# Transformer block with dilated attention, retention, squared-ReLU MLP and gated embedding

A Trainium2 kernel in Tile, and a series of changes to it. Each change is traced through the code, then its result is given.

The kernel runs one block on 512 tokens of width 1024, with the GEMMs' fp32 operands split into hi and lo float32r parts and each GEMM product formed by three TensorE matmuls in `mm3`. Weights stream through three `raw` tiles and are split into `whi` and `wlo` tiles, four slots each, while a queue driven by `later`, `tick` and `force` decides where transposes, softmax and other side work are emitted between matmuls. The first GEMM is a wave that interleaves normalising a token tile, splitting a weight unit and multiplying the pairs that are ready. Attention, retention, the gated mix, the MLP and the final gate follow; their GEMMs accumulate in `psg` banks, and `psa` banks serve transposes and small products. Semaphores and slots come from the scheduler's dependency tracking; in the wave, chosen scalar instructions are also pinned to program order.

## The inputs

The reference program's inputs, by name, type and shape:

~~~text
x: float32 [1, 512, 1024]
p: float32 [1, 1, 512, 256]
w_in: float32 [1, 1024, 9728]
b_gate: float32 [1, 2048]
g_mix: float32 [1, 1024]
q_gain: float32 [1, 3, 128]
k_gain: float32 [1, 3, 128]
ret_gn: float32 [1, 1024]
w_ret_out: float32 [1, 1024, 1024]
w_att_out: float32 [1, 512, 1024]
w_o: float32 [1, 1024, 1024]
g_mlp: float32 [1, 1024]
w_up: float32 [1, 1024, 4096]
w_down: float32 [1, 4096, 1024]
g_ple: float32 [1, 1024]
w_ple_proj: float32 [1, 256, 1024]
w_ple_gate: float32 [1, 1024, 1024]
~~~

## The kernel

This version passes the check below.

~~~python
from contextlib import ExitStack
import numpy as np
import concourse.bacc as bacc
import concourse.bass as bass
import concourse.tile as tile
from concourse import mybir
from concourse.bass_utils import run_bass_kernel_spmd
from concourse.masks import make_identity
F32 = mybir.dt.float32
F32R = mybir.dt.float32r
AF = mybir.ActivationFunctionType
ALU = mybir.AluOpType
AX = mybir.AxisListType
P = 128
S = 512
D = 1024
NT = S // P
KD = D // P
DFF = 4 * D
NF = DFF // 512
H = 4
HD = 128
NG = 3
DIL = 4
EPS = 1e-6
SCALE = HD ** -0.5
NEG = -3.0e38
WARM = 12
RQ, RK, RV, RG = 0, 512, 1024, 2048
AQ, AK, AV = 3072, 4608, 6144
GR, GA = 7680, 8704
def shape_constants():
    f = np.float32
    pos = np.arange(S, dtype=f)
    lin = np.arange(64, dtype=f) * f(1 / 63)
    ret = (1 / (10000.0 ** lin.astype(np.float64)).astype(f)).astype(f)
    rope = np.power(10000.0, (-np.arange(0, HD, 2, dtype=f) / f(HD)).astype(np.float64)).astype(f)
    cst = np.zeros((2, S, 2, HD), f)
    for n, fr in enumerate((rope, ret)):
        ang = (pos[:, None] * fr[None]).astype(np.float64)
        c, s = np.cos(ang).astype(f), np.sin(ang).astype(f)
        cst[n, :, 0] = np.concatenate([c, c], 1)
        cst[n, :, 1] = np.concatenate([-s, s], 1)
    i, j = np.arange(P)[:, None], np.arange(P)[None]
    mask = np.full((P, 4 * P), NEG, f)
    mask[:, 0:P][j >= i] = 0.0
    mask[:, P : 2 * P][j <= i] = 0.0
    mask[:, 2 * P : 3 * P][j <= i] = 0.0
    mask[:, 3 * P :][(j <= i) & ((i - j) % 4 == 0)] = 0.0
    log_g = np.log1p(-np.exp2(-5.0 - np.arange(H, dtype=np.float64)))
    d = np.arange(S)[None] - np.arange(P)[:, None]
    dec = np.exp(log_g[:, None, None] * np.maximum(d, 0)[None]) * (HD ** -0.5)
    dec = np.where(d[None] >= 0, dec, 0.0).astype(f)
    return {"c_rot": cst.reshape(2 * S, 2 * HD), "c_mask": mask, "c_dec": dec}
def R(ap):
    return ap.bitcast(F32R)
class Block:
    def __init__(self, ctx, tc, a):
        self.tc, self.nc, self.a = tc, tc.nc, a
        pool = lambda n, b, **k: ctx.enter_context(tc.tile_pool(name=n, bufs=b, **k))
        self.const = pool("const", 1)
        self.wraw = pool("wraw", 3)
        self.wsp = pool("wsp", 4)
        self.bigp = pool("bigp", 16)
        self.tmpp = pool("tmpp", 12)
        self.tabp = pool("tabp", 4)
        self.sm = pool("sm", 8)
        self.psg = pool("psg", 4, space=bass.MemoryType.PSUM)
        self.psa = pool("psa", 4, space=bass.MemoryType.PSUM)
        self.dram = pool("dram", 1, space=bass.MemoryType.DRAM)
        self.n = 0
        self.ev = 0
        self.clock = 0
        self.queue = []
        self.done = set()
        self.pinned = False
        self.plan, self.raws, self.loaded, self.used = [], [], [], 0
    def later(self, lag, fn, key=None):
        self.queue.append((self.clock + lag, fn, key))
    def pop(self, i):
        _, fn, key = self.queue.pop(i)
        fn()
        if key is not None:
            self.done.add(key)
    def tick(self):
        self.clock += 1
        for i, (ready, _, _) in enumerate(self.queue):
            if ready <= self.clock:
                self.pop(i)
                return
    def force(self, key):
        while key not in self.done:
            self.pop(0)
    def nm(self, s):
        self.n += 1
        return f"{s}{self.n}"
    def big(self, s="b"):
        return self.bigp.tile([P, 4, 512], F32, tag="big", name=self.nm(s))
    def tmp(self, s="t"):
        return self.tmpp.tile([P, 512], F32, tag="tmp", name=self.nm(s))
    def small(self, w, s="s"):
        return self.sm.tile([P, w], F32, tag=f"sm{w}", name=self.nm(s))
    def bank(self, s="pa"):
        return self.psa.tile([P, 512], F32, tag="psa", name=self.nm(s))
    def gbank(self, s="pg"):
        return self.psg.tile([P, 512], F32, tag="psg", name=self.nm(s))
    def evac(self, out, in_):
        self.ev ^= 1
        if self.ev:
            self.nc.scalar.activation(out, in_, AF.Copy)
        else:
            self.nc.vector.tensor_copy(out, in_)
    AHEAD = 2
    def plan_rows(self, w, c0, nk, r0=0):
        for u in range(nk // 2):
            self.plan.append((w[r0 + 256 * u : r0 + 256 * (u + 1), c0 : c0 + 512], 2 * u if w is self.w_in else None))
    def plan_cols(self, w, c0, nk):
        for u in range(nk // 4):
            self.plan.append((w[512 * u : 512 * (u + 1), c0 : c0 + 256], 4 * u if w is self.w_in else None))
    def fetch(self, n):
        while len(self.raws) < min(len(self.plan), n):
            src, g0 = self.plan[len(self.raws)]
            raw = self.wraw.tile([P, 1024], F32, tag="raw", name=self.nm("raw"))
            k = src.shape[0] // P
            raw = raw.rearrange("p (k n) -> p k n", k=k)
            self.nc.sync.dma_start(raw, src.rearrange("(k p) n -> p k n", p=P))
            self.raws.append((raw, g0))
    def ahead(self, n):
        while len(self.loaded) < min(len(self.plan), self.used + n):
            self.fetch(len(self.loaded) + 1)
            self.loaded.append(self.split_unit(*self.raws[len(self.loaded)]))
    def units(self, n):
        self.ahead(n + (0 if self.pinned else self.AHEAD))
        out = self.loaded[self.used : self.used + n]
        self.used += n
        return out
    def split_unit(self, raw, g0):
        nc = self.nc
        k = raw.shape[1]
        hi = self.wsp.tile([P, 1024], F32, tag="whi", name=self.nm("whi")).rearrange("p (k n) -> p k n", k=k)
        lo = self.wsp.tile([P, 1024], F32, tag="wlo", name=self.nm("wlo")).rearrange("p (k n) -> p k n", k=k)
        if g0 is None:
            nc.scalar.activation(R(hi), raw, AF.Copy)
            nc.vector.tensor_tensor(R(lo), raw, hi, op=ALU.subtract)
        else:
            for i in range(k):
                g = self.gcol[:, g0 + i : g0 + i + 1]
                self.pin(nc.scalar.activation(R(hi[:, i]), raw[:, i], AF.Copy, scale=g))
                nc.vector.scalar_tensor_tensor(R(lo[:, i]), raw[:, i], g, hi[:, i], op0=ALU.mult, op1=ALU.subtract)
        return R(hi), R(lo)
    def mm3(self, ps, sh, sl, mh, ml, first, last):
        t = self.nc.tensor
        t.matmul(ps, sh, mh, start=first, stop=False)
        t.matmul(ps, sh, ml, start=False, stop=False)
        t.matmul(ps, sl, mh, start=False, stop=last)
    def rows_gemm(self, act, nk, consume, perm=False, group=2, need=None, wave=None):
        banks = [None] * NT
        nu = nk // 2
        if wave is not None:
            us = []
            def part(t, u):
                if u == 0:
                    banks[t] = self.gbank()
                wh, wl = us[u]
                for k in range(2):
                    kk = 2 * u + k
                    sh, sl = self.stat(act, kk, t, perm)
                    self.mm3(banks[t], sh, sl, wh[:, k], wl[:, k], kk == 0, kk == nk - 1)
                if u == nu - 1:
                    consume(t, banks[t])
            for m in range(NT):
                self.pinned = True
                wave(m)
                us += self.units(1)
                if m < NT - 1:
                    for t in range(m):
                        part(t, m)
                self.force(("h", m, 1))
                if m < NT - 1:
                    for u in range(m + 1):
                        part(m, u)
                self.pinned = False
            for t in range(NT - 1):
                part(t, NT - 1)
                part(NT - 1, t)
                self.ahead(t + 1)
            part(NT - 1, NT - 1)
            return
        for u0 in range(0, nu, group):
            us = self.units(min(group, nu - u0))
            for t in range(NT):
                if need is not None:
                    need(t)
                if u0 == 0:
                    banks[t] = self.gbank()
                for u, (wh, wl) in enumerate(us):
                    for k in range(2):
                        kk = 2 * (u0 + u) + k
                        sh, sl = self.stat(act, kk, t, perm)
                        self.mm3(banks[t], sh, sl, wh[:, k], wl[:, k], kk == 0, kk == nk - 1)
                    if u0 + u < nu - 1:
                        self.tick()
                if u0 + len(us) == nu:
                    consume(t, banks[t])
                    self.tick()
    def stat(self, act, k, t, perm):
        out = []
        for part in act:
            c = part[k // 4][:, k % 4]
            out.append(R(c.rearrange("p (l r) -> p r l", r=DIL)[:, t] if perm else c[:, t * P : (t + 1) * P]))
        return out
    def cols_gemm(self, act, nk, consume):
        banks = [self.gbank(), self.gbank()]
        nu = nk // 4
        us = self.units(nu)
        for n in range(2):
            for u, (wh, wl) in enumerate(us):
                for k in range(4):
                    kk = 4 * u + k
                    c = slice(n * P, (n + 1) * P)
                    self.mm3(banks[n], wh[:, k, c], wl[:, k, c],
                             R(act[0][kk // 4][:, kk % 4]), R(act[1][kk // 4][:, kk % 4]),
                             kk == 0, kk == nk - 1)
                    if kk == nk - 1:
                        consume(n, banks[n])
                    if k % 2:
                        self.tick()
    def pin(self, ins):
        if self.pinned:
            self.tc.keep_in_program_order(ins)
    def rstd(self, ss, w, count):
        v, r = self.small(w, "v"), self.small(w, "r")
        self.nc.vector.tensor_scalar(v, ss, 1.0 / count, EPS, op0=ALU.mult, op1=ALU.add)
        self.nc.gpsimd.tensor_tensor(r, v, self.mhalf[:, :w], op=ALU.pow)
        return r
    def split_T(self, src, t, gcol, c, dst):
        nc = self.nc
        for part in src:
            n = part.shape[1] // P
            ps = self.bank("pt")
            for k in range(n):
                nc.tensor.transpose(ps[:, k * P : (k + 1) * P], part[:, k * P : (k + 1) * P], self.ident)
            for k in range(n):
                if gcol is None:
                    break
                i, o = ps[:, k * P : (k + 1) * P], slice(t * P, (t + 1) * P)
                kk = c + k
                g = gcol(kk)
                hi, lo = dst[0][kk // 4][:, kk % 4, o], dst[1][kk // 4][:, kk % 4, o]
                nc.scalar.activation(R(hi), i, AF.Copy, scale=g)
                nc.vector.scalar_tensor_tensor(R(lo), i, g, hi, op0=ALU.mult, op1=ALU.subtract)
            if gcol is None:
                pv = ps.rearrange("p (k t) -> p k t", k=4)
                hi, lo = (d[c // 4][:, :, t * P : (t + 1) * P] for d in dst)
                self.pin(nc.scalar.activation(R(hi), pv, AF.Copy))
                nc.vector.tensor_tensor(R(lo), pv, hi, op=ALU.subtract)
            c += n
    def norm_T(self, x, t, goff, dst, key, lag):
        nc = self.nc
        ss = self.small(2, "ss")
        for h in range(2):
            j = self.tmp("j")
            self.pin(nc.scalar.activation(j, x[:, h * 512 : (h + 1) * 512], AF.Square, accum_out=ss[:, h : h + 1]))
        s1 = self.small(1, "s1")
        nc.vector.tensor_tensor(s1, ss[:, 0:1], ss[:, 1:2], op=ALU.add)
        r = self.rstd(s1, 1, D)
        for h in range(2):
            y = self.tmp("y")
            nc.vector.tensor_scalar(y, x[:, h * 512 : (h + 1) * 512], r, None, op0=ALU.mult)
            gain = None if goff is None else lambda k: self.gcol[:, goff + k : goff + k + 1]
            self.later(lag, lambda y=y, h=h: self.split_T([y], t, gain, 4 * h, dst), (key, t, h))
    def new_act(self, nbig, s):
        return ([self.big(s + "h") for _ in range(nbig)], [self.big(s + "l") for _ in range(nbig)])
    def setup(self):
        nc, a = self.nc, self.a
        rows = self.const.tile([48, P], F32, name="rows")
        names = ("g_mix", "ret_gn", "g_mlp", "g_ple", "b_gate")
        def row_loads(ns):
            for n in ns:
                o, k = 8 * names.index(n), a[n].shape[1] // P
                nc.sync.dma_start(rows[o : o + k], a[n][0].rearrange("(k p) -> k p", p=P))
        row_loads(names[:1])
        self.x_tiles = []
        xb = [self.big("x") for _ in range(2)]
        for t in range(NT):
            v = xb[t // 2].rearrange("p (t c) n -> p t (c n)", t=2)[:, t % 2]
            for h in range(2):
                c = slice(h * 512, (h + 1) * 512)
                nc.sync.dma_start(v[:, c], a["x"][0, t * P : (t + 1) * P, c])
            self.fetch(min(t + 1, 3))
            self.x_tiles.append(v)
        self.ident = self.const.tile([P, P], F32, name="ident")
        make_identity(nc, self.ident)
        warm = self.tmp("warm")
        nc.vector.memset(warm, 0.0)
        wb, wps = warm.bitcast(mybir.dt.bfloat16), self.bank("warm")
        for _ in range(WARM):
            nc.tensor.matmul(wps, wb[:, :P], wb[:, :512], start=True, stop=True)
        self.mhalf = self.const.tile([P, H], F32, name="mhalf")
        nc.gpsimd.memset(self.mhalf, -0.5)
        self.gcol = self.const.tile([P, 48], F32, name="gcol")
        def turn(lo, hi):
            ps = self.bank()
            nc.tensor.transpose(ps[:, lo:hi], rows[lo:hi], self.ident[lo:hi, lo:hi])
            nc.vector.tensor_copy(self.gcol[:, lo:hi], ps[:, lo:hi])
        turn(0, 8)
        row_loads(names[1:])
        self.turn_rows = lambda: turn(0, 48)
        self.rot_c = self.big("rotc")
        rc = self.rot_c.rearrange("p (s u) (v e) -> p s (u v) e", s=2, v=2)
        for s in range(2):
            nc.sync.dma_start(rc[:, s], a["c_rot"][s * S : (s + 1) * S].rearrange("(t p) e -> p t e", p=P))
        self.rc = rc
        mg = self.big("mg")
        self.mask = mg[:, 0]
        nc.sync.dma_start(self.mask, a["c_mask"])
        gv = mg.rearrange("p a b -> p (a b)")[:, 512:].rearrange("p (n w) -> p n w", n=4)
        for n, name in enumerate(("q_gain", "k_gain")):
            g = a[name][0]
            nc.sync.dma_start(gv[:, 2 * n], bass.AP(tensor=g.tensor, offset=g.offset, ap=[[0, P], [1, NG * HD]]))
            for half in range(2):
                nc.sync.dma_start(
                    gv[:, 2 * n + 1].rearrange("p (g e) -> p g e", g=NG)[:, :, half * 64 : half * 64 + 64],
                    bass.AP(tensor=g.tensor, offset=g.offset + 64 * (1 - half), ap=[[0, P], [HD, NG], [1, 64]]))
        self.gains = gv
    def rotate(self, zn, C, Sn):
        nc = self.nc
        t1, t2, o = self.tmp("ro"), self.tmp("ro"), self.tmp("ro")
        v4 = lambda ap: ap.rearrange("p (h e) -> p h e", h=H)
        bc = lambda ap, w: ap.unsqueeze(1).to_broadcast([P, H, w])
        nc.gpsimd.tensor_tensor(v4(t1), v4(zn), bc(C, HD), op=ALU.mult)
        for half in range(2):
            o0, i0 = half * 64, 64 - half * 64
            nc.vector.tensor_tensor(v4(t2)[:, :, o0 : o0 + 64], v4(zn)[:, :, i0 : i0 + 64],
                                    bc(Sn[:, o0 : o0 + 64], 64), op=ALU.mult)
        nc.vector.tensor_tensor(o, t1, t2, op=ALU.add)
        return o
    def heads_T(self, rots, perm, lag):
        out = self.big("hT")
        def head(h):
            ps = self.bank("ph")
            for t in range(NT):
                self.nc.tensor.transpose(ps[:, t * P : (t + 1) * P], rots[t][:, h * HD : (h + 1) * HD], self.ident)
            if perm:
                self.evac(out[:, h].rearrange("p (r l) -> p r l", r=DIL), ps.rearrange("p (l r) -> p r l", r=DIL))
            else:
                self.evac(out[:, h], ps)
        for h in range(H):
            self.later(lag, lambda h=h: head(h))
        return out
    def tables(self, g, n):
        C = self.tabp.tile([P, NT, HD], F32, tag="tab", name=self.nm("C"))
        Sn = self.tabp.tile([P, NT, HD], F32, tag="tab", name=self.nm("S"))
        for o, part, gi in ((C, 0, 2 * n), (Sn, 1, 2 * n + 1)):
            ins = self.nc.gpsimd.tensor_tensor(
                o, self.rc[:, 0, :, part * HD : (part + 1) * HD],
                self.gains[:, gi, g * HD : (g + 1) * HD].unsqueeze(1).to_broadcast([P, NT, HD]), op=ALU.mult)
            if g == 0:
                self.tc.keep_in_program_order(ins)
        return C, Sn
    def att_proj(self, g, n, **kw):
        nc = self.nc
        tabs = [] if kw else [self.tables(g, n)]
        rots = []
        def consume(t, ps):
            ss = self.small(H, "ss")
            j = self.tmp("j")
            for h in range(H):
                c = slice(h * HD, (h + 1) * HD)
                nc.scalar.activation(j[:, c], ps[:, c], AF.Square, accum_out=ss[:, h : h + 1])
            r = self.rstd(ss, H, HD)
            zn = self.tmp("zn")
            nc.vector.tensor_tensor(zn.rearrange("p (h e) -> p h e", h=H), ps.rearrange("p (h e) -> p h e", h=H),
                                    r.unsqueeze(2).to_broadcast([P, H, HD]), op=ALU.mult)
            if not tabs:
                tabs.append(self.tables(g, n))
            C, Sn = tabs[0]
            rots.append(self.rotate(zn, C[:, t], Sn[:, t]))
        self.rows_gemm(self.hT, KD, consume, **kw)
        return self.heads_T(rots, g > 0, 8)
    def v_proj(self, perm):
        v = self.big("v")
        self.rows_gemm(self.hT, KD, lambda t, ps: self.evac(v[:, t], ps), perm=perm)
        return v
    def softmax(self, sc, w, nh, mask, m, l):
        nc = self.nc
        s, e = self.tmp("sm"), self.tmp("se")
        sv = s[:, : nh * w].rearrange("p (h e) -> p h e", h=nh)
        nc.vector.tensor_tensor(sv, sc[:, : nh * w].rearrange("p (h e) -> p h e", h=nh),
                                mask.unsqueeze(1).to_broadcast([P, nh, w]), op=ALU.add)
        nc.vector.tensor_reduce(m, sv, axis=AX.X, op=ALU.max)
        nb = self.small(nh, "nb")
        nc.vector.tensor_scalar(nb, m, -SCALE, None, op0=ALU.mult)
        for h in range(nh):
            c = slice(h * w, (h + 1) * w)
            nc.scalar.activation(e[:, c], s[:, c], AF.Exp, bias=nb[:, h : h + 1], scale=SCALE,
                                 accum_out=l[:, h : h + 1])
        return e
    def transpose4(self, e):
        ps = self.bank("pe")
        for k in range(4):
            self.nc.tensor.transpose(ps[:, k * P : (k + 1) * P], e[:, k * P : (k + 1) * P], self.ident)
        pT = self.tmp("pT")
        self.evac(pT, ps)
        return pT
    def attention(self, g, **kw):
        nc = self.nc
        qT = self.att_proj(g, 0, **kw)
        if g == 0:
            self.later(4, self.turn_rows)
        kT = self.att_proj(g, 1)
        v = self.v_proj(g > 0)
        oT = self.big("oT")
        st = self.const.tile([P, NT, 2, H], F32, name=f"st{g}")
        def scores(r):
            m, l = st[:, r, 0], st[:, r, 1]
            rs = slice(r * P, (r + 1) * P)
            es, pTs = [], []
            wide = g == 0 and r > 0
            if not wide:
                sc = self.bank("sc")
                for h in range(H):
                    nc.tensor.matmul(sc[:, h * P : (h + 1) * P], qT[:, h, rs], kT[:, h, rs], start=True, stop=True)
                es.append(self.softmax(sc, P, H, self.mask[:, 128 * (g + 1) : 128 * (g + 2)], m, l))
            else:
                for hp in range(2):
                    sc = self.bank("sc")
                    for h in range(2):
                        nc.tensor.matmul(sc[:, h * 256 : (h + 1) * 256], qT[:, 2 * hp + h, rs],
                                         kT[:, 2 * hp + h, (r - 1) * P : (r + 1) * P], start=True, stop=True)
                    hs = slice(2 * hp, 2 * hp + 2)
                    es.append(self.softmax(sc, 256, 2, self.mask[:, 0:256], m[:, hs], l[:, hs]))
            for e in es:
                self.later(8, lambda e=e: pTs.append(self.transpose4(e)))
            self.later(13, lambda: values(r, wide, pTs), ("att", g, r))
        def values(r, wide, pTs):
            po = self.bank("po")
            for h in range(H):
                if wide:
                    blocks = [(r - 1 + b, pTs[h // 2][:, (2 * (h % 2) + b) * P : (2 * (h % 2) + b + 1) * P])
                              for b in range(2)]
                else:
                    blocks = [(r, pTs[0][:, h * P : (h + 1) * P])]
                for b, (vt, pt) in enumerate(blocks):
                    nc.tensor.matmul(po[:, h * P : (h + 1) * P], v[:, vt, h * HD : (h + 1) * HD], pt,
                                     start=b == 0, stop=b == len(blocks) - 1)
            pv = po.rearrange("p (h i) -> p h i", h=H)
            if g > 0:
                self.evac(oT[:, :, r * P : (r + 1) * P], pv)
            else:
                ov = oT.rearrange("p h (q a l) -> p h q a l", q=DIL, a=NT)
                self.evac(ov[:, :, :, r], pv.rearrange("p h (l q) -> p h q l", q=DIL))
        for r in range(NT):
            self.later(2, lambda r=r: scores(r))
        return oT, st
    def to_strided(self, st):
        nc = self.nc
        d = self.dram.tile([S, 2 * H], F32, name="st_dram")
        nc.sync.dma_start(d.rearrange("(a u) c -> u a c", u=P), st.rearrange("p a k h -> p a (k h)"))
        out = self.const.tile([P, NT, 2, H], F32, name="st0p")
        nc.sync.dma_start(out.rearrange("p r k h -> p (r k h)"), d.rearrange("(l r) c -> l (r c)", r=DIL))
        return out
    def merge(self, groups, oh, ol):
        nc = self.nc
        groups[0] = (groups[0][0], self.to_strided(groups[0][1]))
        t3 = lambda s: self.sm.tile([P, NT, H], F32, tag="sm16", name=self.nm(s))
        M, den = t3("M"), None
        ms = [st[:, :, 0] for _, st in groups]
        ls = [st[:, :, 1] for _, st in groups]
        nc.vector.tensor_tensor(M, ms[0], ms[1], op=ALU.max)
        M2 = t3("M")
        nc.vector.tensor_tensor(M2, M, ms[2], op=ALU.max)
        es = []
        for g in range(NG):
            d, e, w = t3("d"), t3("e"), t3("w")
            nc.vector.tensor_tensor(d, ms[g], M2, op=ALU.subtract)
            nc.scalar.activation(e, d, AF.Exp, scale=SCALE)
            nc.vector.tensor_tensor(w, e, ls[g], op=ALU.mult)
            es.append(e)
            if den is None:
                den = w
            else:
                n = t3("n")
                nc.vector.tensor_tensor(n, den, w, op=ALU.add)
                den = n
        inv = t3("inv")
        nc.vector.reciprocal(inv, den)
        cs = []
        for g in range(NG):
            c = t3("c")
            nc.vector.tensor_tensor(c, es[g], inv, op=ALU.mult)
            cs.append(c)
        accs = [None] * H
        nat = lambda ap: ap.rearrange("p (l r) -> p r l", r=DIL)
        def weigh(h, g):
            self.force(("att", g, NT - 1))
            ps = self.bank("pc")
            for r in range(DIL):
                nc.tensor.transpose(ps[:, r * P : (r + 1) * P],
                                    cs[g][:, r, h : h + 1].to_broadcast([P, P]), self.ident)
            t = self.tmp("mt")
            nc.vector.tensor_tensor(t, groups[g][0][:, h], ps, op=ALU.mult)
            if g == 0:
                accs[h] = t
                return
            n = self.tmp("mt")
            nc.gpsimd.tensor_tensor(n, accs[h], t, op=ALU.add)
            accs[h] = n
            if g == NG - 1:
                av = n.rearrange("p (r l) -> p r l", r=DIL)
                nc.scalar.activation(R(nat(oh[:, h])), av, AF.Copy)
                nc.vector.tensor_tensor(R(nat(ol[:, h])), av, nat(oh[:, h]), op=ALU.subtract)
        for h in range(H):
            for g in range(NG):
                self.later(8, lambda h=h, g=g: weigh(h, g), ("O", h, g))
    def ret_proj(self):
        rots = []
        def consume(t, ps):
            z = self.tmp("rz")
            self.nc.scalar.activation(z, ps, AF.Copy)
            rots.append(self.rotate(z, self.rc[:, 1, t, :HD], self.rc[:, 1, t, HD:]))
        self.rows_gemm(self.hT, KD, consume)
        return self.heads_T(rots, False, 7)
    def retention(self):
        nc = self.nc
        dec = self.big("dec")
        nc.sync.dma_start(dec, self.a["c_dec"].rearrange("h p c -> p h c"))
        qT = self.ret_proj()
        kT = self.ret_proj()
        A = ([], [])
        for pr in range(2):
            v = self.v_proj(False)
            G = self.big("G")
            def consume(t, ps):
                s = self.tmp("sg")
                nc.scalar.activation(s, ps, AF.Sigmoid)
                nc.vector.tensor_tensor(G[:, t], s, ps, op=ALU.mult)
            self.rows_gemm(self.hT, KD, consume)
            for part in A:
                part.append(self.big("A"))
            for hh in range(2):
                self.ret_head(2 * pr + hh, qT, kT, v, G, dec, A)
        return A
    def ret_head(self, h, qT, kT, v, G, dec, A):
        nc = self.nc
        c = slice((h % 2) * 256, (h % 2) * 256 + 256)
        sT = []
        def scores(j):
            w = S - j * P
            sc = self.bank("rs")
            nc.tensor.matmul(sc[:, :w], kT[:, h, j * P : (j + 1) * P], qT[:, h, j * P :], start=True, stop=True)
            t = self.tmp("rsT")
            nc.vector.tensor_tensor(t[:, :w], sc[:, :w], dec[:, h, :w], op=ALU.mult)
            sT.append(t)
        def values(i):
            y = self.bank("ry")[:, :256]
            ss = self.small(1, "ss")
            for j in range(i + 1):
                nc.tensor.matmul(y, sT[j][:, (i - j) * P : (i - j + 1) * P], v[:, j, c], start=j == 0, stop=j == i)
            At = self.tmp("At")
            nc.scalar.activation(At[:, 256:], y, AF.Square, accum_out=ss)
            r = self.rstd(ss, 1, 256)
            nc.vector.scalar_tensor_tensor(At[:, :256], y, r, G[:, i, c], op0=ALU.mult, op1=ALU.mult)
            self.later(3, lambda: self.split_T([At[:, :256]], i, lambda k: self.gcol[:, 8 + k : 9 + k], 2 * h, A),
                       ("A", h, i))
        for j in range(NT):
            self.later(0, lambda j=j: scores(j))
        for i in range(NT):
            self.later(2, lambda i=i: values(i))
    def mix(self, A, O):
        nc = self.nc
        mx = self.new_act(2, "m")
        for c in range(0, 4, 2):
            parts = {}
            for br, act, nk, bo in (("a", O, H, 40), ("r", A, KD, 32)):
                for cc in (c, c + 1):
                    sg = []
                    def gate(n, ps):
                        s = self.tmp("gs")
                        b = bo + 2 * cc + n
                        nc.scalar.activation(s, ps, AF.Sigmoid, bias=self.gcol[:, b : b + 1])
                        sg.append(s)
                    def branch(n, ps):
                        t = self.tmp("gt")
                        nc.vector.tensor_tensor(t, sg[n], ps, op=ALU.mult)
                        kk = 2 * cc + n
                        if br == "a":
                            parts[kk] = t
                            return
                        m = self.tmp("gm")
                        nc.gpsimd.tensor_tensor(m, t, parts[kk], op=ALU.add)
                        hi, lo = mx[0][kk // 4][:, kk % 4], mx[1][kk // 4][:, kk % 4]
                        nc.scalar.activation(R(hi), m, AF.Copy)
                        nc.vector.tensor_tensor(R(lo), m, hi, op=ALU.subtract)
                    self.cols_gemm(self.hT, KD, gate)
                    for h in range(H):
                        if br == "a":
                            self.force(("O", h, NG - 1))
                        else:
                            for i in range(NT):
                                self.force(("A", h, i))
                    self.cols_gemm(act, nk, branch)
        return mx
    def plan_mix(self):
        for c in range(0, 4, 2):
            for gate, w, nk in ((GA, self.a["w_att_out"][0], H), (GR, self.a["w_ret_out"][0], KD)):
                for cc in (c, c + 1):
                    self.plan_cols(self.w_in, gate + 256 * cc, KD)
                    self.plan_cols(w, 256 * cc, nk)
    def tail(self, mx):
        nc, a = self.nc, self.a
        xb = [self.big("x1") for _ in range(2)]
        xs = [xb[t // 2].rearrange("p (t c) n -> p t (c n)", t=2)[:, t % 2] for t in range(NT)]
        for t in range(NT):
            nc.sync.dma_start(xs[t], a["x"][0, t * P : (t + 1) * P])
        def add(half):
            def f(t, ps):
                v = xs[t][:, half * 512 : (half + 1) * 512]
                nc.vector.tensor_tensor(v, v, ps, op=ALU.add)
            return f
        pT = self.big("pT")
        for t in range(NT):
            pt = self.tmp("p")
            nc.sync.dma_start(pt[:, :256], a["p"][0, 0, t * P : (t + 1) * P])
            def turn(t=t, pt=pt):
                ps = self.bank("pp")
                for k in range(2):
                    nc.tensor.transpose(ps[:, k * P : (k + 1) * P], pt[:, k * P : (k + 1) * P], self.ident)
                hi, lo = pT[:, 0:2, t * P : (t + 1) * P], pT[:, 2:4, t * P : (t + 1) * P]
                pv = ps[:, :256].rearrange("p (k t) -> p k t", k=2)
                nc.scalar.activation(R(hi), pv, AF.Copy)
                nc.vector.tensor_tensor(R(lo), pv, hi, op=ALU.subtract)
            self.later(4, turn, ("p", t))
        self.rows_gemm(mx, KD, add(0))
        h2 = self.new_act(2, "h2")
        def last(t, ps):
            add(1)(t, ps)
            self.norm_T(xs[t], t, 16, h2, "h2", 6)
        self.rows_gemm(mx, KD, last)
        pp = [self.big("pp") for _ in range(2)]
        for half in range(2):
            self.rows_gemm(([pT[:, 0:2]], [pT[:, 2:4]]), 2, lambda t, ps: self.evac(pp[half][:, t], ps),
                           need=lambda t: self.force(("p", t)))
        for t in range(NT):
            for h in range(2):
                self.force(("h2", t, h))
        h3 = None
        us = {}
        for f in range(NF + 1):
            if f < NF:
                u = self.new_act(1, "u")
                us[f] = u
                for c in range(2):
                    def act(n, ps):
                        r, q = self.tmp("ur"), self.tmp("uq")
                        nc.scalar.activation(r, ps, AF.Relu)
                        nc.gpsimd.tensor_tensor(q, r, r, op=ALU.mult)
                        hi, lo = u[0][0][:, 2 * c + n], u[1][0][:, 2 * c + n]
                        nc.scalar.activation(R(hi), q, AF.Copy)
                        nc.vector.tensor_tensor(R(lo), q, hi, op=ALU.subtract)
                    self.cols_gemm(h2, KD, act)
            if f > 0:
                ub = us.pop(f - 1)
                for half in range(2):
                    cons = add(half)
                    if f == NF and half == 1:
                        h3 = self.new_act(2, "h3")
                        def cons(t, ps):
                            add(1)(t, ps)
                            self.norm_T(xs[t], t, 24, h3, "h3", 3)
                    self.rows_gemm(ub, 4, cons)
        out = self.a["out"][0]
        for half in range(2):
            def fin(t, ps):
                for q in range(2):
                    i = slice(q * 256, (q + 1) * 256)
                    c = slice(half * 512 + q * 256, half * 512 + (q + 1) * 256)
                    s, o = self.tmp("fs"), self.tmp("fo")
                    nc.scalar.activation(s[:, i], ps[:, i], AF.Sigmoid)
                    nc.vector.tensor_tensor(o[:, i], s[:, i], pp[half][:, t, i], op=ALU.mult)
                    nc.vector.tensor_tensor(s[:, i], o[:, i], xs[t][:, c], op=ALU.add)
                    nc.sync.dma_start(out[t * P : (t + 1) * P, c], s[:, i])
            self.rows_gemm(h3, KD, fin, need=lambda t: self.force(("h3", t, 1)), group=(4, 2)[half])
    def make_plan(self):
        a, w = self.a, self.w_in
        for g in range(NG):
            for c in (AQ, AK, AV):
                self.plan_rows(w, c + 512 * g, KD)
        for c in (RQ, RK, RV, RG, RV + 512, RG + 512):
            self.plan_rows(w, c, KD)
        self.plan_mix()
        for half in range(2):
            self.plan_rows(a["w_o"][0], 512 * half, KD)
        for half in range(2):
            self.plan_rows(a["w_ple_proj"][0], 512 * half, 2)
        for f in range(NF + 1):
            if f < NF:
                for c in range(2):
                    self.plan_cols(a["w_up"][0], 512 * f + 256 * c, KD)
            if f > 0:
                for half in range(2):
                    self.plan_rows(a["w_down"][0], 512 * half, 4, 512 * (f - 1))
        for half in range(2):
            self.plan_rows(a["w_ple_gate"][0], 512 * half, KD)
    def run(self):
        self.w_in = self.a["w_in"][0]
        self.make_plan()
        self.setup()
        self.hT = self.new_act(2, "h")
        norm = lambda t: self.norm_T(self.x_tiles[t], t, None, self.hT, "h", 0)
        groups = [self.attention(g, **({"wave": norm} if g == 0 else {})) for g in range(NG)]
        oh, ol = self.big("oh"), self.big("ol")
        self.later(12, lambda: self.merge(groups, oh, ol))
        A = self.retention()
        mx = self.mix(A, ([oh], [ol]))
        self.tail(mx)
        assert self.used == len(self.plan) and not self.queue
_INS = ["x", "p", "w_in", "b_gate", "g_mix", "q_gain", "k_gain", "ret_gn", "w_ret_out", "w_att_out", "w_o",
        "g_mlp", "w_up", "w_down", "g_ple", "w_ple_proj", "w_ple_gate"]
def kernel(**inputs):
    nc = bacc.Bacc("TRN2", target_bir_lowering=False, num_devices=1)
    data = {n: np.ascontiguousarray(inputs[n]) for n in _INS}
    data.update(shape_constants())
    arrays, aps = {}, {}
    for n, v in data.items():
        arrays[f"in_{n}"] = v
        aps[n] = nc.dram_tensor(f"in_{n}", v.shape, mybir.dt.from_np(v.dtype), kind="ExternalInput").ap()
    aps["out"] = nc.dram_tensor("out_0", (1, S, D), F32, kind="ExternalOutput").ap()
    with tile.TileContext(nc) as tc:
        with ExitStack() as ctx:
            Block(ctx, tc, aps).run()
    r = run_bass_kernel_spmd(nc, [arrays], core_ids=[0])
    return r.results[0]["out_0"]
~~~

## The check

Each version is built for the chip and then run in the instruction-level simulator with its race detector on. The run must end, and the outputs must be finite and agree with the reference within bounds. A version can fail by a data race (a PSUM bank conflict among them), a semaphore race, a deadlock, NaN or inf, wrong values, a read of memory that it has not written, or a refusal by the build. The simulator fills memory that was never written with NaN and refuses most reads of bytes that still belong to an earlier tile. Tile gives a tile its slot at its first write; tiles of one tag take their slots in the order in which the code first writes them, while other ready work may be reordered; a deadlock over slots is found when the kernel is built.

## Change 1, to the kernel above

~~~diff
--- before.py
+++ after.py
@@ -130,7 +130,7 @@
             self.fetch(len(self.loaded) + 1)
             self.loaded.append(self.split_unit(*self.raws[len(self.loaded)]))
     def units(self, n):
-        self.ahead(n + (0 if self.pinned else self.AHEAD))
+        self.ahead(n + (self.AHEAD if self.used else 0))
         out = self.loaded[self.used : self.used + n]
         self.used += n
         return out
@@ -182,9 +182,8 @@
                 self.pinned = False
             for t in range(NT - 1):
                 part(t, NT - 1)
-                part(NT - 1, t)
-                self.ahead(t + 1)
-            part(NT - 1, NT - 1)
+            for u in range(nu):
+                part(NT - 1, u)
             return
         for u0 in range(0, nu, group):
             us = self.units(min(group, nu - u0))
@@ -352,15 +351,13 @@
         C = self.tabp.tile([P, NT, HD], F32, tag="tab", name=self.nm("C"))
         Sn = self.tabp.tile([P, NT, HD], F32, tag="tab", name=self.nm("S"))
         for o, part, gi in ((C, 0, 2 * n), (Sn, 1, 2 * n + 1)):
-            ins = self.nc.gpsimd.tensor_tensor(
+            self.nc.gpsimd.tensor_tensor(
                 o, self.rc[:, 0, :, part * HD : (part + 1) * HD],
                 self.gains[:, gi, g * HD : (g + 1) * HD].unsqueeze(1).to_broadcast([P, NT, HD]), op=ALU.mult)
-            if g == 0:
-                self.tc.keep_in_program_order(ins)
         return C, Sn
     def att_proj(self, g, n, **kw):
         nc = self.nc
-        tabs = [] if kw else [self.tables(g, n)]
+        C, Sn = self.tables(g, n)
         rots = []
         def consume(t, ps):
             ss = self.small(H, "ss")
@@ -372,9 +369,6 @@
             zn = self.tmp("zn")
             nc.vector.tensor_tensor(zn.rearrange("p (h e) -> p h e", h=H), ps.rearrange("p (h e) -> p h e", h=H),
                                     r.unsqueeze(2).to_broadcast([P, H, HD]), op=ALU.mult)
-            if not tabs:
-                tabs.append(self.tables(g, n))
-            C, Sn = tabs[0]
             rots.append(self.rotate(zn, C[:, t], Sn[:, t]))
         self.rows_gemm(self.hT, KD, consume, **kw)
         return self.heads_T(rots, g > 0, 8)
@@ -431,8 +425,8 @@
                     hs = slice(2 * hp, 2 * hp + 2)
                     es.append(self.softmax(sc, 256, 2, self.mask[:, 0:256], m[:, hs], l[:, hs]))
             for e in es:
-                self.later(8, lambda e=e: pTs.append(self.transpose4(e)))
-            self.later(13, lambda: values(r, wide, pTs), ("att", g, r))
+                self.later(6, lambda e=e: pTs.append(self.transpose4(e)))
+            self.later(10, lambda: values(r, wide, pTs), ("att", g, r))
         def values(r, wide, pTs):
             po = self.bank("po")
             for h in range(H):
@@ -635,7 +629,7 @@
         h2 = self.new_act(2, "h2")
         def last(t, ps):
             add(1)(t, ps)
-            self.norm_T(xs[t], t, 16, h2, "h2", 6)
+            self.norm_T(xs[t], t, 16, h2, "h2", 4)
         self.rows_gemm(mx, KD, last)
         pp = [self.big("pp") for _ in range(2)]
         for half in range(2):
~~~

The change lets `units` split weights two ahead inside the pinned wave, reorders the wave's last parts, builds group 0's tables before the GEMM without pinning them, and shortens three lags. Two things are to be checked: whether every pinned write of a `whi` tile can get its slot without needing work placed behind it, and whether `pTs` is complete when `values` reads it.

`self.wsp = pool("wsp", 4)` allows four live `whi` tiles. `units` now runs `self.ahead(n + (self.AHEAD if self.used else 0))` inside the wave. At m = 0 it splits unit 0. At m = 1 the target is 1 + 3 = 4, so units 1, 2 and 3 take the other three slots. At m = 2 the target is 5, and unit 4 needs a fifth tile.

Its write is the pinned activation in `split_unit`, which waits for unit 0 to be released. Unit 0 is still to be read by `part(2, 0)`, which needs column block 2 of `hT`. That block comes from `self.pin(nc.scalar.activation(R(hi), pv, AF.Copy))`, emitted by `self.force(("h", m, 1))` after `us += self.units(1)`. The split waits for the part, the part for the evacuation, and the evacuation is pinned behind the split on the same engine. No slot can free, so the circle is closed.

For `pTs`, `scores` queues the transposes ahead of `values`, with lags 6 and 10, and `tick` takes the first ready entry; that place holds. The wave deadlocks.

Verdict: it deadlocks.

Result: the version deadlocked.

~~~text
DeadlockException: Deadlock detected!
Tile C187_889 (needed by I-891, InstTensorTensor from kernel.py::354) is waiting for a slot of tag 'tab' of pool 'tabp' (bufs=4); all of that tag's slots are held by C109_486, C15_147, S110_487, S16_148.
Tile whi57_278 (needed by I-280, InstActivation from kernel.py::148) is waiting for a slot of tag 'whi' of pool 'wsp' (bufs=4); all of that tag's slots are held by whi25_166, whi38_208, whi40_214, whi43_222.
Tile raw114_498 (needed by I-499, InstDMACopy from kernel.py::126) is waiting for a slot of tag 'raw' of pool 'wraw' (bufs=3); all of that tag's slots are held by raw111_490, raw56_276, raw70_344.
If the tiles on a line above must be live at the same time, raise bufs= for their tag or give some of them another tag.
  line 723, in kernel: with tile.TileContext(nc) as tc:
~~~

## Change 2, to the kernel above

~~~diff
--- before.py
+++ after.py
@@ -73,7 +73,6 @@
         self.clock = 0
         self.queue = []
         self.done = set()
-        self.pinned = False
         self.plan, self.raws, self.loaded, self.used = [], [], [], 0
     def later(self, lag, fn, key=None):
         self.queue.append((self.clock + lag, fn, key))
@@ -130,7 +129,7 @@
             self.fetch(len(self.loaded) + 1)
             self.loaded.append(self.split_unit(*self.raws[len(self.loaded)]))
     def units(self, n):
-        self.ahead(n + (0 if self.pinned else self.AHEAD))
+        self.ahead(n + (self.AHEAD if self.used else 0))
         out = self.loaded[self.used : self.used + n]
         self.used += n
         return out
@@ -145,7 +144,7 @@
         else:
             for i in range(k):
                 g = self.gcol[:, g0 + i : g0 + i + 1]
-                self.pin(nc.scalar.activation(R(hi[:, i]), raw[:, i], AF.Copy, scale=g))
+                nc.scalar.activation(R(hi[:, i]), raw[:, i], AF.Copy, scale=g)
                 nc.vector.scalar_tensor_tensor(R(lo[:, i]), raw[:, i], g, hi[:, i], op0=ALU.mult, op1=ALU.subtract)
         return R(hi), R(lo)
     def mm3(self, ps, sh, sl, mh, ml, first, last):
@@ -169,22 +168,21 @@
                 if u == nu - 1:
                     consume(t, banks[t])
             for m in range(NT):
-                self.pinned = True
-                wave(m)
-                us += self.units(1)
-                if m < NT - 1:
-                    for t in range(m):
-                        part(t, m)
-                self.force(("h", m, 1))
-                if m < NT - 1:
-                    for u in range(m + 1):
-                        part(m, u)
-                self.pinned = False
+                with ExitStack() as st:
+                    pass
+                    wave(m)
+                    us += self.units(1)
+                    if m < NT - 1:
+                        for t in range(m):
+                            part(t, m)
+                    self.force(("h", m, 1))
+                    if m < NT - 1:
+                        for u in range(m + 1):
+                            part(m, u)
             for t in range(NT - 1):
                 part(t, NT - 1)
-                part(NT - 1, t)
-                self.ahead(t + 1)
-            part(NT - 1, NT - 1)
+            for u in range(nu):
+                part(NT - 1, u)
             return
         for u0 in range(0, nu, group):
             us = self.units(min(group, nu - u0))
@@ -225,9 +223,6 @@
                         consume(n, banks[n])
                     if k % 2:
                         self.tick()
-    def pin(self, ins):
-        if self.pinned:
-            self.tc.keep_in_program_order(ins)
     def rstd(self, ss, w, count):
         v, r = self.small(w, "v"), self.small(w, "r")
         self.nc.vector.tensor_scalar(v, ss, 1.0 / count, EPS, op0=ALU.mult, op1=ALU.add)
@@ -252,7 +247,7 @@
             if gcol is None:
                 pv = ps.rearrange("p (k t) -> p k t", k=4)
                 hi, lo = (d[c // 4][:, :, t * P : (t + 1) * P] for d in dst)
-                self.pin(nc.scalar.activation(R(hi), pv, AF.Copy))
+                nc.scalar.activation(R(hi), pv, AF.Copy)
                 nc.vector.tensor_tensor(R(lo), pv, hi, op=ALU.subtract)
             c += n
     def norm_T(self, x, t, goff, dst, key, lag):
@@ -260,7 +255,7 @@
         ss = self.small(2, "ss")
         for h in range(2):
             j = self.tmp("j")
-            self.pin(nc.scalar.activation(j, x[:, h * 512 : (h + 1) * 512], AF.Square, accum_out=ss[:, h : h + 1]))
+            nc.scalar.activation(j, x[:, h * 512 : (h + 1) * 512], AF.Square, accum_out=ss[:, h : h + 1])
         s1 = self.small(1, "s1")
         nc.vector.tensor_tensor(s1, ss[:, 0:1], ss[:, 1:2], op=ALU.add)
         r = self.rstd(s1, 1, D)
@@ -352,15 +347,13 @@
         C = self.tabp.tile([P, NT, HD], F32, tag="tab", name=self.nm("C"))
         Sn = self.tabp.tile([P, NT, HD], F32, tag="tab", name=self.nm("S"))
         for o, part, gi in ((C, 0, 2 * n), (Sn, 1, 2 * n + 1)):
-            ins = self.nc.gpsimd.tensor_tensor(
+            self.nc.gpsimd.tensor_tensor(
                 o, self.rc[:, 0, :, part * HD : (part + 1) * HD],
                 self.gains[:, gi, g * HD : (g + 1) * HD].unsqueeze(1).to_broadcast([P, NT, HD]), op=ALU.mult)
-            if g == 0:
-                self.tc.keep_in_program_order(ins)
         return C, Sn
     def att_proj(self, g, n, **kw):
         nc = self.nc
-        tabs = [] if kw else [self.tables(g, n)]
+        C, Sn = self.tables(g, n)
         rots = []
         def consume(t, ps):
             ss = self.small(H, "ss")
@@ -372,9 +365,6 @@
             zn = self.tmp("zn")
             nc.vector.tensor_tensor(zn.rearrange("p (h e) -> p h e", h=H), ps.rearrange("p (h e) -> p h e", h=H),
                                     r.unsqueeze(2).to_broadcast([P, H, HD]), op=ALU.mult)
-            if not tabs:
-                tabs.append(self.tables(g, n))
-            C, Sn = tabs[0]
             rots.append(self.rotate(zn, C[:, t], Sn[:, t]))
         self.rows_gemm(self.hT, KD, consume, **kw)
         return self.heads_T(rots, g > 0, 8)
~~~

The change removes all pinning to program order, lets `units` split two ahead once a unit is used, reorders the wave's last parts, and builds group 0's tables before the GEMM. Two things are to be checked: whether the `whi` and `wlo` slots reused within the wave can be freed by parts emitted later, and whether `tables` reads `rc` and `gains` only after their loads.

The wave's parts read only `us[0]` to `us[3]`, and those four units fill the four `whi` and four `wlo` slots. Unit 4 is split at m = 2 (target 2 + 3 = 5) and unit 5 at m = 3; they wait for units 0 and 1. Unit 0's last reader is `part(3, 0)`, emitted after the loop. It needs block 3 of `hT`, made by `norm_T` and `split_T` from `tmp`, `psa` and small tiles, none from `wsp`. With `pin` gone, those activations are ready work that may pass the waiting split. `part(3, 0)` and `part(3, 1)` then run in the fourth `psg` bank, and the slots come free.

`self.setup()` runs before any `attention` call, so the loads are emitted before `C, Sn = self.tables(g, n)`. The products read `self.rc[:, 0]`, filled by the s = 0 DMA, and `gains` rows 2n and 2n + 1: one broadcast of 384 elements, and two DMAs of 3 x 64 that cover the other 384. Each product is tracked as a read after those writes, and group 0's four tables fit the four `tab` slots.

Verdict: it passes the check.

Result: the version passed the check.

## Change 3, on top of change 2

~~~diff
--- before.py
+++ after.py
@@ -169,7 +169,7 @@
                     consume(t, banks[t])
             for m in range(NT):
                 with ExitStack() as st:
-                    pass
+                    st.enter_context(self.tc.manual_schedule(engines={mybir.EngineType.Activation,mybir.EngineType.DVE}))
                     wave(m)
                     us += self.units(1)
                     if m < NT - 1:
@@ -421,8 +421,8 @@
                     hs = slice(2 * hp, 2 * hp + 2)
                     es.append(self.softmax(sc, 256, 2, self.mask[:, 0:256], m[:, hs], l[:, hs]))
             for e in es:
-                self.later(8, lambda e=e: pTs.append(self.transpose4(e)))
-            self.later(13, lambda: values(r, wide, pTs), ("att", g, r))
+                self.later(6, lambda e=e: pTs.append(self.transpose4(e)))
+            self.later(10, lambda: values(r, wide, pTs), ("att", g, r))
         def values(r, wide, pTs):
             po = self.bank("po")
             for h in range(H):
@@ -625,7 +625,7 @@
         h2 = self.new_act(2, "h2")
         def last(t, ps):
             add(1)(t, ps)
-            self.norm_T(xs[t], t, 16, h2, "h2", 6)
+            self.norm_T(xs[t], t, 16, h2, "h2", 4)
         self.rows_gemm(mx, KD, last)
         pp = [self.big("pp") for _ in range(2)]
         for half in range(2):
~~~

The change puts each step of the wave under `manual_schedule` for the Activation and DVE engines, and shortens the lags of `transpose4`, `values` and the `h2` norm. Two things are to be checked: whether each `whi` and `wlo` write in the wave can get its slot without needing work placed later on those engines, and whether `pTs` is filled before `values` reads it.

`whi` and `wlo` have four slots each. At m = 1 `ahead` reaches 1 + 3 = 4 units, so units 0 to 3 hold all four. At m = 2 it reaches 5, and `split_unit` for unit 4 is emitted at `us += self.units(1)`. Its first write, the `whi` activation, needs unit 0's slot.

Unit 0 must still serve `part(2, 0)`, which reads block 2 of `hT`. The hi of that block is the Activation instruction `nc.scalar.activation(R(hi), pv, AF.Copy)`, emitted by `self.force(("h", m, 1))` further down the same `with` block. `manual_schedule` holds that block's Activation instructions in written order, so the evacuation stands behind the split. The split waits for `part(2, 0)`, the part waits for the evacuation, and the evacuation waits for the split. Unit 4's `wlo` write on DVE reads that `whi`, so it is stuck behind the same wait.

`pTs` holds: its transposes are queued before `values` and become ready at lag 6 against 10, and both `tick` and `force` reach them first. The circle over `whi` stops the build.

Verdict: it deadlocks.

Result: the version deadlocked.

~~~text
DeadlockException: Deadlock detected!
Tile C187_901 (needed by I-903, InstTensorTensor from kernel.py::350) is waiting for a slot of tag 'tab' of pool 'tabp' (bufs=4); all of that tag's slots are held by C109_498, C15_147, S110_499, S16_148.
Tile whi57_286 (needed by I-288, InstActivation from kernel.py::147) is waiting for a slot of tag 'whi' of pool 'wsp' (bufs=4); all of that tag's slots are held by whi25_168, whi38_213, whi40_219, whi43_227.
Tile raw114_510 (needed by I-511, InstDMACopy from kernel.py::125) is waiting for a slot of tag 'raw' of pool 'wraw' (bufs=3); all of that tag's slots are held by raw111_502, raw56_284, raw70_355.
Tile pa119_544 (needed by I-545, InstMatmult from kernel.py::299) is waiting for a slot of tag 'psa' of pool 'psa' (bufs=4); all of that tag's slots are held by pt59_304, pt60_311, pt73_363, pt74_370.
[cut]
~~~

## Change 4, on top of change 2

~~~diff
--- before.py
+++ after.py
@@ -73,6 +73,7 @@
         self.clock = 0
         self.queue = []
         self.done = set()
+        self.pinned = False
         self.plan, self.raws, self.loaded, self.used = [], [], [], 0
     def later(self, lag, fn, key=None):
         self.queue.append((self.clock + lag, fn, key))
@@ -152,12 +153,15 @@
         t.matmul(ps, sh, mh, start=first, stop=False)
         t.matmul(ps, sh, ml, start=False, stop=False)
         t.matmul(ps, sl, mh, start=False, stop=last)
-    def rows_gemm(self, act, nk, consume, perm=False, group=2, need=None, wave=None):
+    def rows_gemm(self, act, nk, consume, perm=False, group=2, need=None, wave=False):
         banks = [None] * NT
         nu = nk // 2
-        if wave is not None:
+        if wave:
             us = []
-            def part(t, u):
+            for t, u in sorted(((t, u) for t in range(NT) for u in range(nu)), key=lambda p: (max(p), p)):
+                if u == len(us):
+                    us += self.units(1)
+                need(t)
                 if u == 0:
                     banks[t] = self.gbank()
                 wh, wl = us[u]
@@ -167,22 +171,6 @@
                     self.mm3(banks[t], sh, sl, wh[:, k], wl[:, k], kk == 0, kk == nk - 1)
                 if u == nu - 1:
                     consume(t, banks[t])
-            for m in range(NT):
-                with ExitStack() as st:
-                    pass
-                    wave(m)
-                    us += self.units(1)
-                    if m < NT - 1:
-                        for t in range(m):
-                            part(t, m)
-                    self.force(("h", m, 1))
-                    if m < NT - 1:
-                        for u in range(m + 1):
-                            part(m, u)
-            for t in range(NT - 1):
-                part(t, NT - 1)
-            for u in range(nu):
-                part(NT - 1, u)
             return
         for u0 in range(0, nu, group):
             us = self.units(min(group, nu - u0))
@@ -300,7 +288,7 @@
             nc.vector.tensor_copy(self.gcol[:, lo:hi], ps[:, lo:hi])
         turn(0, 8)
         row_loads(names[1:])
-        self.turn_rows = lambda: turn(0, 48)
+        self.later(20, lambda: turn(0, 48))
         self.rot_c = self.big("rotc")
         rc = self.rot_c.rearrange("p (s u) (v e) -> p s (u v) e", s=2, v=2)
         for s in range(2):
@@ -396,8 +384,6 @@
     def attention(self, g, **kw):
         nc = self.nc
         qT = self.att_proj(g, 0, **kw)
-        if g == 0:
-            self.later(4, self.turn_rows)
         kT = self.att_proj(g, 1)
         v = self.v_proj(g > 0)
         oT = self.big("oT")
@@ -421,8 +407,8 @@
                     hs = slice(2 * hp, 2 * hp + 2)
                     es.append(self.softmax(sc, 256, 2, self.mask[:, 0:256], m[:, hs], l[:, hs]))
             for e in es:
-                self.later(8, lambda e=e: pTs.append(self.transpose4(e)))
-            self.later(13, lambda: values(r, wide, pTs), ("att", g, r))
+                self.later(6, lambda e=e: pTs.append(self.transpose4(e)))
+            self.later(10, lambda: values(r, wide, pTs), ("att", g, r))
         def values(r, wide, pTs):
             po = self.bank("po")
             for h in range(H):
@@ -625,7 +611,7 @@
         h2 = self.new_act(2, "h2")
         def last(t, ps):
             add(1)(t, ps)
-            self.norm_T(xs[t], t, 16, h2, "h2", 6)
+            self.norm_T(xs[t], t, 16, h2, "h2", 4)
         self.rows_gemm(mx, KD, last)
         pp = [self.big("pp") for _ in range(2)]
         for half in range(2):
@@ -697,8 +683,15 @@
         self.make_plan()
         self.setup()
         self.hT = self.new_act(2, "h")
-        norm = lambda t: self.norm_T(self.x_tiles[t], t, None, self.hT, "h", 0)
-        groups = [self.attention(g, **({"wave": norm} if g == 0 else {})) for g in range(NG)]
+        normed = []
+        def need(t):
+            while len(normed) < min(t + 2, NT):
+                n = len(normed)
+                self.norm_T(self.x_tiles[n], n, None, self.hT, "h", 0)
+                normed.append(n)
+            with self.tc.high_priority():
+                self.force(("h", t, 1))
+        groups = [self.attention(g, **({"need": need, "wave": True} if g == 0 else {})) for g in range(NG)]
         oh, ol = self.big("oh"), self.big("ol")
         self.later(12, lambda: self.merge(groups, oh, ol))
         A = self.retention()
~~~

The change rewrites the wave as one sorted loop over parts with a `need` callback that norms ahead and forces transposes at high priority, queues the full `gcol` turn during setup, and shortens three lags. Two things are to be checked: whether `turn(0, 48)`, wherever `force` pops it, leaves `gcol` right for every reader, and whether `whi` slots reused in the loop can be freed.

`turn(0, 8)` writes `gcol` columns 0 to 7, then `row_loads(names[1:])` loads rows 8 to 47, and only then is `turn(0, 48)` queued. It is the first queue entry. The first `need(0)` calls `self.force(("h", t, 1))`, which pops index 0 whatever its lag, so the full turn is emitted there. Before it only unit 0's split reads `gcol`, columns 0 and 1. The full turn rewrites columns 0 to 7 from unchanged rows, with the same values, and fills 8 to 47 ahead of the retention, gate and later norm readers. Tracked dependencies order each read against both copies.

The sorted loop calls `units(1)` at (0,0), (0,1), (0,2) and (0,3). Targets are 1, 4, 5 and 6, so units 0 to 3 fill the four `whi` slots and units 4 and 5 wait. All sixteen parts read units 0 to 3 only. Unit 0's last reader is (3,0), whose `hT` block is made from `tmp` and `psa` tiles. No activation is pinned, so that work can pass the waiting split, (3,0) runs, and the slot is released.

Verdict: it passes the check.

Result: the version passed the check.
